# A change to a kernel

A Trainium2 kernel in raw Bass. Each change is traced through the code before it is run; then its result is given, and at the end why.

## The inputs

From the reference program:

~~~python
D_MODEL = 1024
BATCH = 1
SEQ = 512
DEPTH = 2
DEC_BATCH = 8
DEC_SEQ = 1
PAST_LEN = 512
PAGE_SIZE = 128
DEPTH_A = DEPTH // 2
DEPTH_B = DEPTH - DEPTH_A
A_HEAD = 64
A_HEADS = D_MODEL // A_HEAD
LORA_DECAY = 64
LORA_AAA = 64
LORA_MV = 32
LORA_GATE = 160
LNX_EPS = 64e-5
WINDOWS = (128, 512, 2048)
DILATIONS = (1, 4, 16)
N_GROUPS_B = len(WINDOWS)
B_HEAD = 64
B_HEADS_PER_GROUP = D_MODEL // B_HEAD
B_KV_HEADS = 4
B_REP = B_HEADS_PER_GROUP // B_KV_HEADS
QBLOCK = 128
N_BUCKETS = 32
MAX_DISTANCE = 2048
MOE_GROUPS = 4
MOE_EXPERTS_PER_GROUP = 4
MOE_EXPERTS = MOE_GROUPS * MOE_EXPERTS_PER_GROUP
MOE_TOP_K = 2
MOE_HIDDEN = 512
ALPHA = (2.0 * DEPTH) ** 0.25
BETA = (8.0 * DEPTH) ** -0.25
LN_EPS = 1e-5
kernel_name = 'yoco_rwkv7_dilated_hmoe_step'
~~~

The reference program's inputs, by name, type and shape:

~~~text
x_prompt: float32 [1, 512, 1024]
x_sample: float32 [8, 1, 1024]
state_a_wkv: float32 [1, 8, 16, 64, 64]
state_a_shift: float32 [1, 8, 1024]
cache_kv_g0: float32 [8, 128, 2, 4, 64]
cache_kv_g1: float32 [8, 512, 2, 4, 64]
cache_kv_g2: float32 [8, 512, 2, 4, 64]
ln_g: float32 [2, 2, 1024]
ln_b: float32 [2, 2, 1024]
a_mu: float32 [1, 6, 1024]
a_w_rkv: float32 [1, 3, 1024, 1024]
a_w0: float32 [1, 1024]
a_w1: float32 [1, 1024, 64]
a_w2: float32 [1, 64, 1024]
a_a0: float32 [1, 1024]
a_a1: float32 [1, 1024, 64]
a_a2: float32 [1, 64, 1024]
a_v0: float32 [0, 1024]
a_v1: float32 [0, 1024, 32]
a_v2: float32 [0, 32, 1024]
a_g1: float32 [1, 1024, 160]
a_g2: float32 [1, 160, 1024]
a_k_k: float32 [1, 1024]
a_k_a: float32 [1, 1024]
a_r_k: float32 [1, 16, 64]
a_lnx_g: float32 [1, 1024]
a_lnx_b: float32 [1, 1024]
a_w_o: float32 [1, 1024, 1024]
b_w_kv: float32 [1024, 3, 2, 4, 64]
b_w_q: float32 [1, 1024, 3072]
b_w_o: float32 [1, 1024, 1024]
rel_bias: float32 [32, 48]
moe_w_gc: float32 [2, 1024, 4]
moe_b_gc: float32 [2, 4]
moe_w_gf: float32 [2, 1024, 4, 4]
moe_b_gf: float32 [2, 4, 4]
moe_w_gate: float32 [2, 16, 1024, 512]
moe_w_up: float32 [2, 16, 1024, 512]
moe_w_down: float32 [2, 16, 512, 1024]
~~~

## The kernel

This version passes the check below. Parts that the changes do not touch are left out, as marked.

~~~python
import math
from contextlib import ExitStack
import numpy as np
import concourse.bass as bass
from concourse import mybir
F32 = mybir.dt.float32
I32 = mybir.dt.int32
U32 = mybir.dt.uint32
ACT = mybir.ActivationFunctionType
ALU = mybir.AluOpType
AX = mybir.AxisListType.X
D = 1024
SEQ = 512
REQ = 8
ROWS = SEQ + REQ
TILES = 5
KT = D // 128
HALF = ROWS // 2
HEADS = 16
HD = 64
PAIRS = HEADS // 2
CHUNK = 64
CHUNKS = SEQ // CHUNK
EXPERTS = 16
GROUPS = 4
HIDDEN = 512
ALPHA = 4.0 ** 0.25
LN_EPS = 1e-5
LNX_EPS = 64e-5
KVH = 4
REP = 4
NEG = -1.0e30
DECAY = -math.exp(-0.5)
RING = 6
# ... lines 35 to 42 left out
def tile_rows(t):
    return 128 if t < 4 else REQ
RKV_END = 12
TIME_OUT_END = RKV_END + 4
MOE0_END = TIME_OUT_END + 6 * EXPERTS
KV_END = MOE0_END + 6
ATT_OUT_END = KV_END + 16
MOE1_END = ATT_OUT_END + 6 * EXPERTS
# ... lines 51 to 57 left out
        self.at, self.parts, self.n = {}, [], 0
    def add(self, name, a):
        full = np.zeros((128, a.shape[1]), np.float32)
        full[:a.shape[0]] = a
        self.at[name] = (self.n, a.shape[1])
        self.parts.append(full)
        self.n += a.shape[1]
# ... lines 65 to 81 left out
    own = [(0, True)] * 3
# ... lines 83 to 119 left out
class Core:
    def __init__(self, nc, stack, io):
        self.nc, self.io, self.stack = nc, io, stack
        self.names = 0
        self.layout = constants()
        self.banks = [stack.enter_context(nc.psum_tensor(f"bank{i}", [128, 512], F32)) for i in range(8)]
# ... lines 126 to 130 left out
        self.slot_free = nc.alloc_semaphore("weight_slot_free")
# ... lines 132 to 142 left out
        self.used = 0
    def sem(self, name):
        self.names += 1
        self.phase.append(self.nc.alloc_semaphore(f"{name}_{self.names}"))
        return self.phase[-1]
# ... lines 148 to 151 left out
    def sb(self, stack, name, shape, dt=F32):
        self.names += 1
        return stack.enter_context(self.nc.sbuf_tensor(f"{name}_{self.names}", shape, dt))
# ... lines 155 to 157 left out
    def c(self, name, rows=128):
        at, n = self.layout.at[name]
        return self.const[0:rows, at:at + n]
    def att(self, table, name, rows=128):
        layout, tile = table
        at, n = layout.at[name]
# ... lines 164 to 177 left out
    def take_chunk(self, pe):
        i = self.used
        pe.wait_ge(self.landed[self.slot_of[i]], self.lands_at[i])
        self.used += 1
        return self.slots[self.slot_of[i]]
def columns(w, at, n=256):
    return w.rearrange("(k p) n -> p k n", p=128)[:, :, at:at + n]
def as_k(n):
    return lambda slot: slot[:, 0:8 * n].rearrange("p (k n) -> p k n", k=8)
class Feed:
    def __init__(self, core, chunks):
        self.core, self.chunks = core, chunks
    def upto(self, sp, used_here, stop, pool=range(RING)):
        core = self.core
        while core.issued < stop and core.held_by[core.oldest(pool)] < core.used_at_block + used_here:
            view, src = self.chunks[core.issued]
            core.load_chunk(sp, view, src, pool)
def to_feature_major(core, rows, feats, feed=None, wait=None):
    nc, ps = core.nc, core.banks
    turned, copied = core.sem("turned"), core.sem("turn_copied")
    core.used_at_block = core.used
    with nc.Block() as block:
        @block.sync
        def _(sp):
            if feed:
                feed.upto(sp, 0, RKV_END)
        @block.tensor
        def _(pe):
            for b in range(2 * TILES):
                tile, half = divmod(b, 2)
                n = tile_rows(tile)
                if b >= 8:
                    pe.wait_ge(copied, b - 7)
                for q in range(4):
                    kt = 4 * half + q
                    ins = pe.transpose(ps[b % 8][:, q * 128:q * 128 + n], rows[0:n, tile, kt * 128:(kt + 1) * 128],
                                       core.c("ident")[0:n, 0:n])
                ins.then_inc(turned, 1)
        @block.vector
        def _(dve):
            for b in range(2 * TILES):
                tile, half = divmod(b, 2)
                n = tile_rows(tile)
                dve.wait_ge(turned, b + 1)
                src = ps[b % 8][:, :].rearrange("p (q t) -> p q t", q=4)[:, :, 0:n]
                dve.tensor_copy(feats[:, 4 * half:4 * half + 4, tile * 128:tile * 128 + n], src).then_inc(copied, 1)
def time_mix_projections(core, vecs, out, kk, feed, low_dram):
    nc, ps, io = core.nc, core.banks, core.io
    with ExitStack() as own:
# ... lines 227 to 233 left out
        order = ("r", "w", "a", "g", "k", "v")
# ... lines 235 to 237 left out
        second, low = room[:, 1040:1040 + D], room[:, 2064:2064 + ROWS]
        g1 = room[:, 2584:2584 + 1280].rearrange("p (k n) -> p k n", k=KT)
        low_ga, low_gb = room[:, 0:ROWS], room[0:32, ROWS:2 * ROWS]
        half = lambda h: slice(h * HALF, (h + 1) * HALF)
        pair = lambda job, h: ps[2 * (job % 4) + h]
        upper, lower = slice(0, 64), slice(64, 128)
        S = core.sem
        ident_in, x_in, shift_in, vectors_in = S("ident_landed"), [S(f"x_landed{t}") for t in range(TILES)], S("shift_landed"), S("vectors_landed")
        const_in, small_in = S("const_landed"), S("lowrank_weights_landed")
        turned, kept_lo, kept_hi, vec_turned, vec_kept, sh_turned = (
            S("x_turned"), S("x_copied_low"), S("x_copied_high"), S("vectors_turned"), S("vectors_copied"), S("shift_turned"))
        edge, delta_made, mixed, mix_used = S("delta_edge"), S("delta_made"), S("mix_ready"), S("mix_used")
        mm, ev = S("product_ready"), S("product_evacuated")
# ... lines 251 to 255 left out
        core.used_at_block = core.used
        with nc.Block() as block:
# ... lines 258 to 286 left out
            def _(pool):
                for l in range(2):
                    pool.dma_start(core.router[:, l, :, 0:4], io["moe_w_gc"][l].rearrange("(k p) g -> p k g", p=128)).then_inc(core.router_landed, 16)
                    pool.dma_start(core.router[:, l, :, 4:20], io["moe_w_gf"][l].rearrange("(k p) g e -> p k (g e)", p=128)).then_inc(core.router_landed, 16)
                    pool.dma_start(core.router_bias[:, l, 0:4], io["moe_b_gc"][l:l + 1].to_broadcast([128, 4])).then_inc(core.router_landed, 16)
                    pool.dma_start(core.router_bias[:, l, 4:20], io["moe_b_gf"][l:l + 1].rearrange("o g e -> o (g e)").to_broadcast([128, 16])).then_inc(core.router_landed, 16)
# ... lines 293 to 406 left out
                def turn(t):
                    n = tile_rows(t)
                    dve.wait_ge(turned, t + 1)
                    src = ps[2 * (t % 4)][:, :].rearrange("p (q t) -> p q t", q=4)[:, :, 0:n]
                    dve.tensor_copy(x[:, 0:4, t * 128:t * 128 + n], src).then_inc(kept_lo, 1)
# ... lines 412 to 470 left out
            def _(act):
                act.dma_start(vrows[0:48, :], io["a_mu"][0].rearrange("c (k p) -> (c k) p", p=128)).then_inc(vectors_in, 16)
                at = 48
                for name in ("a_w0", "a_a0", "a_k_k", "a_k_a", "a_r_k", "a_lnx_g", "a_lnx_b"):
                    src = io[name][0]
                    src = src.rearrange("(k a) b -> k (a b)", a=2) if name == "a_r_k" else src.rearrange("(k p) -> k p", p=128)
                    act.dma_start(vrows[at:at + 8, :], src).then_inc(vectors_in, 16)
                    at += 8
                for t in range(TILES):
                    n = tile_rows(t)
                    act.wait_ge(turned, t + 1)
                    src = ps[2 * (t % 4) + 1][:, :].rearrange("p (q t) -> p q t", q=4)[:, :, 0:n]
# ... lines 483 to 526 left out
def time_mix_chunks(core, f, kk):
    nc, ps, io = core.nc, core.banks, core.io
    QUADS = PAIRS // 2
    with ExitStack() as own:
# ... lines 531 to 551 left out
        PIECE = HD // 8
        st = [core.sb(own, f"state{i}", [128, PIECE, HD])[:, :, :] for i in range(2)]
# ... lines 554 to 566 left out
        S = core.sem
# ... lines 568 to 579 left out
        rows = (slice(0, 64), slice(64, 128))
        ident = core.c("ident")
        over = lambda name, shape: core.c(name).rearrange("p (o t) -> p o t", o=1).to_broadcast([128] + shape)
        over2 = lambda name: core.c(name).rearrange("p (o u t) -> p o u t", o=1, u=1).to_broadcast([128, QUADS, 2, CHUNK])
        at = lambda c: slice(c * CHUNK, (c + 1) * CHUNK)
# ... lines 585 to 592 left out
        with nc.Block() as block:
# ... lines 594 to 789 left out
                def add(k, l):
                    dve.wait_ge(d_ready, 5 * k + l)
                    for hp in range(2):
                        t = blocks(Tt[k % 2][:, :, hp], l, 1)
                        dve.tensor_tensor(t, t, packed(piece(hp, 256, 32), l), ALU.subtract).then_inc(tt_new, 1)
# ... lines 795 to 880 left out
            def _(act):
# ... lines 882 to 888 left out
                def copy_t(k, l):
                    act.wait_ge(t_turned, 5 * k + l)
                    src = ps[2][:, :].rearrange("p (q t) -> p q t", q=PAIRS)
# ... lines 892 to 923 left out
                def copy_vector(n):
                    act.wait_ge(vec_turned, n + 1)
                    for h in range(2):
                        act.activation(halves[2 * n + h][0:REQ], ps[5 + h][0:REQ, :], ACT.Exp if names[n][0] == "w" else ACT.Copy,
                                       scale=DECAY if names[n][0] == "w" else 1.0).then_inc(vec_copied, 1)
# ... lines 929 to 998 left out
        copied, stored = core.sem("state_copied"), core.sem("state_stored")
        back, turned = core.sem("step_y_landed"), core.sem("step_y_turned")
        with nc.Block() as block:
            @block.tensor
            def _(pe):
                for p in range(PAIRS):
                    ins = pe.transpose(ps[p // 4][0:64, (p % 4) * 128:(p % 4) * 128 + 128], M[:, p], core.c("ident"))
                ins.then_inc(done, 1)
                pe.wait_ge(back, 16)
                for kt in range(KT):
                    ins = pe.transpose(ps[2][:, kt * 8:kt * 8 + 8], yrows[:, kt * 128:(kt + 1) * 128], ident[0:REQ, 0:REQ])
                ins.then_inc(turned, 1)
            @block.vector
            def _(dve):
                dve.wait_ge(done, 1)
                for b in range(2):
                    ins = dve.tensor_copy(Sout[:, 4 * b:4 * b + 4], ps[b][0:64, :].rearrange("p (q s) -> p q s", q=4))
                    ins.then_inc(copied, 1)
                dve.wait_ge(turned, 1)
                dve.tensor_copy(f["w"][:, :, SEQ:ROWS], ps[2][:, 0:64].rearrange("p (k r) -> p k r", k=KT))
            @block.sync
            def _(sp):
                sp.dma_start(yrows, y_dram).then_inc(back, 16)
                sp.wait_ge(copied, 2)
                out = core.io["wkv_prompt"][0, 0].rearrange("h i j -> i h j")
                sp.dma_start(out, Sout.rearrange("i q (e j) -> i (q e) j", e=2)).then_inc(stored, 16)
                sp.wait_ge(stored, 16)
def time_mix_gate(core, vecs, f, kk, rows, feed, low_dram):
    nc, ps, io = core.nc, core.banks, core.io
    y, yc, root, r, k, v = f["w"], f["a"], kk, f["r"], f["k"], f["v"]
    with ExitStack() as own:
        g2a, g2b = core.sb(own, "g2a", [128, D])[:, :], core.sb(own, "g2b", [32, D])[:, :]
        low_a, low_b = core.sb(own, "low_a", [128, ROWS])[:, :], core.sb(own, "low_b", [32, ROWS])[:, :]
        half = lambda h: slice(h * HALF, (h + 1) * HALF)
        S = core.sem
        low_in, rows_in = S("gate_weights_landed"), S("rows_landed")
        scaled, product = S("r_scaled"), S("rk_product")
# ... lines 1036 to 1039 left out
        core.used_at_block = core.used
        with nc.Block() as block:
            @block.sync
            def _(sp):
                sp.dma_start(low_a, low_dram[0:128]).then_inc(low_in, 16)
                sp.dma_start(low_b, low_dram[128:160]).then_inc(low_in, 16)
                sp.dma_start(g2a, io["a_g2"][0, 0:128]).then_inc(low_in, 16)
                sp.dma_start(g2b, io["a_g2"][0, 128:160]).then_inc(low_in, 16)
                feed.upto(sp, 0, TIME_OUT_END)
                for t in range(4):
                    sp.dma_start(rows[:, t, :], io["x_prompt"][0, t * 128:(t + 1) * 128, :]).then_inc(rows_in, 16)
                sp.dma_start(rows[0:REQ, 4, :], io["x_sample"].rearrange("b s d -> (b s) d")).then_inc(rows_in, 16)
                sp.wait_ge(rows_in, 80)
            @block.gpsimd
            def _(pool):
                for kt in range(KT):
                    pool.tensor_tensor(r[:, kt], r[:, kt], vecs[:, 80 + kt:81 + kt].to_broadcast([128, ROWS]), ALU.mult).then_inc(scaled, 1)
                    pool.wait_ge(scaled, kt + 1)
                    pool.tensor_tensor(r[:, kt], r[:, kt], k[:, kt], ALU.mult).then_inc(product, 1)
            @block.tensor
            def _(pe):
# ... lines 1061 to 1080 left out
                def gate(kt):
# ... lines 1082 to 1089 left out
                    cols = slice(kt * 128, (kt + 1) * 128)
# ... lines 1091 to 1106 left out
            def _(act):
# ... lines 1108 to 1119 left out
                def roots(lo):
                    for kt in range(lo, lo + 4):
                        act.wait_ge(logged, kt + 1)
                        act.activation(root[:, kt], root[:, kt], ACT.Exp, scale=-0.5).then_inc(rooted, 1)
# ... lines 1124 to 1132 left out
            def _(dve):
                def weigh(kt):
                    dve.wait_ge(summed, kt + 1)
                    for h in range(2):
                        ins = dve.tensor_tensor(v[:, kt, half(h)], ps[2 + h][:, 0:HALF], v[:, kt, half(h)], ALU.mult)
                    ins.then_inc(bonus, 1)
                def finish(kt):
                    dve.wait_ge(rooted, kt + 1)
                    dve.scalar_tensor_tensor(yc[:, kt], yc[:, kt], vecs[:, 88 + kt:89 + kt], root[:, kt], ALU.mult, ALU.mult).then_inc(part, 1)
# ... lines 1142 to 1146 left out
                    for h in range(2):
                        ins = dve.tensor_tensor(y[:, kt, half(h)], ps[2 * gate_pair(kt) + h][:, 0:HALF], yc[:, kt, half(h)], ALU.mult)
                    ins.then_inc(done, 1)
                for kt in range(KT):
                    weigh(kt)
                    if kt >= 4:
# ... lines 1153 to 1204 stand in the diff
    with ExitStack() as own:
        gain = core.sb(own, "gain", [128, D])
        shift = core.sb(own, "shift", [128, D])
        stats = core.sb(own, "stats", [128, TILES, 2, 6])
        mv = core.sb(own, "mv", [128, TILES, 4])
        got, st, root = core.sem("norm_weights"), core.sem("norm_stats"), core.sem("norm_root")
        scaled, final, out = core.sem("norm_scaled"), core.sem("norm_final"), core.sem("norm_stored")
        ag = core.sem("norm_aggregated")
        if combine:
            plan, results = combine, core.expert_out
            pair = [core.sb(own, f"pair{t}", [128, 2, D]) for t in range(TILES)]
            gat, sums = [core.sem(f"pair_gathered{t}") for t in range(TILES)], core.sem("combine_sums")
        core.used_at_block = core.used
        with nc.Block() as block:
            @block.scalar
            def _(act):
                act.dma_start(gain[:, :], io["ln_g"][layer, which:which + 1, :].to_broadcast([128, D])).then_inc(got, 16)
                act.dma_start(shift[:, :], io["ln_b"][layer, which:which + 1, :].to_broadcast([128, D])).then_inc(got, 16)
                for t in range(TILES):
                    n = tile_rows(t)
                    act.wait_ge(ag, 2 * t + 2)
                    act.activation(mv[0:n, t, 2:3], mv[0:n, t, 3:4], ACT.Ln).then_inc(root, 1)
                    act.wait_ge(root, 2 * t + 1)
                    act.activation(mv[0:n, t, 2:3], mv[0:n, t, 2:3], ACT.Exp, scale=-0.5).then_inc(root, 1)
            @block.vector
            def _(dve):
                def statistics(t):
# ... lines 1232 to 1239 left out
                    for h in range(2):
                        dve.bn_stats(stats[0:n, t, h, :], rows[0:n, t, h * 512:(h + 1) * 512]).then_inc(st, 1)
                    dve.wait_ge(st, 2 * t + 2)
                    dve.bn_aggr(mv[0:n, t, 0:2], stats[0:n, t].rearrange("p a b -> p (a b)")).then_inc(ag, 1)
                    dve.wait_ge(ag, 2 * t + 1)
                    dve.tensor_scalar(mv[0:n, t, 3:4], mv[0:n, t, 1:2], LN_EPS, None, ALU.add).then_inc(ag, 1)
                def centre(t):
                    n = tile_rows(t)
                    if t == 0:
                        dve.wait_ge(got, 32)
                    dve.scalar_tensor_tensor(rows[0:n, t, :], rows[0:n, t, :], mv[0:n, t, 0:1], gain[0:n, :], ALU.subtract, ALU.mult).then_inc(scaled, 1)
                def normalise(t):
                    n = tile_rows(t)
                    dve.wait_ge(root, 2 * t + 2)
                    dve.wait_ge(scaled, t + 1)
                    dve.scalar_tensor_tensor(final_rows[0:n, t, :], rows[0:n, t, :], mv[0:n, t, 2:3], shift[0:n, :], ALU.mult, ALU.add).then_inc(final, 1)
# ... lines 1256 to 1266 left out
            def _(pool):
                if combine:
                    for t in range(TILES):
                        n = tile_rows(t)
                        for k in range(2):
                            pool.indirect_dma_start(out=pair[t][0:n, k, :], out_offset=None, in_=results,
                                                    in_offset=bass.IndirectOffsetOnAxis(ap=plan["slots"][0:n, k, t:t + 1], axis=0)).then_inc(gat[t], 16)
            @block.sync
            def _(sp):
                count = 0
                if then:
                    feed, stop = then
                    for t in range(TILES):
                        sp.wait_ge(gat[t], 32)
                    feed.upto(sp, 0, stop)
                for t in range(TILES):
                    sp.wait_ge(final, t + 1)
                    for dst in stores(t):
                        sp.dma_start(dst, final_rows[0:tile_rows(t), t, :]).then_inc(out, 16)
                        count += 16
                if count:
                    sp.wait_ge(out, count)
def query_chunk(w, g, a, b):
    views, parts = [], []
    for r in range(2):
        for nb in range(2):
            at = g * D + ((2 * a + nb) * REP + 2 * b + r) * HD
# ... lines 1294 to 1311 left out
def expert_layer(core, rows, x, layer, plan, feed, stop):
    nc, ps, io = core.nc, core.banks, core.io
    with ExitStack() as own:
        extra = core.sb(own, "ring_extra", [128, EXTRA, SLOT])
        core.slots = core.slots[0:RING] + [extra[:, i] for i in range(EXTRA)]
        every = range(RING + EXTRA)
        wr, br = core.router[:, layer], core.router_bias[:, layer]
# ... lines 1319 to 1323 left out
        at = core.sb(own, "at", [128, TILES, 16])
# ... lines 1325 to 1327 left out
        xe = [core.sb(own, f"xe{i}", [128, D]) for i in range(2)]
# ... lines 1329 to 1331 left out
        hT = core.sb(own, "hT", [128, SUBS, 128])
        lgT = xT[:, :, :].rearrange("p k t -> p (k t)")
        over = hid[:, :, :].rearrange("p u k -> p (u k)")[:, 0:112].rearrange("p (e k) -> p e k", e=16)
        ge = hT[:, :, :].rearrange("p u k -> p (u k)")[:, 0:16 * SPILLS].rearrange("p (w e) -> p w e", e=16)
# ... lines 1336 to 1342 stand in the diff
        gu, sd, gd, hd = core.sem("gate_up"), core.sem("sigmoid"), core.sem("gated"), core.sem("hidden")
        ht, hc = core.sem("hidden_turned"), core.sem("hidden_copied")
        yd, yc, ys = core.sem("down"), core.sem("down_copied"), [core.sem(f"down_stored{i}") for i in range(2)]
        v = {n: core.sem("spill_" + n) for n in ("x_turned", "x_copied", "gate_up", "sigmoid", "gated", "hidden",
                                                 "turned", "h_copied", "down", "y_copied", "stored", "slot_free", "x_landed", "passed")}
        v_landed = [core.sem(f"spill_weights_landed{j}") for j in range(2)]
        core.used_at_block = core.used
# ... lines 1350 to 1354 left out
        with nc.Block() as block:
            @block.vector
            def _(dve):
# ... lines 1358 to 1360 left out
                    if name:
                        steps[name] = count["n"]
                    dve.wait_ge(d, count["n"])
                def by_tile(a):
# ... lines 1365 to 1375 stand in the diff
                step(dve.tensor_reduce(L[:, 0:4, :], ps[2][:, :].rearrange("p (t g c) -> p t c g", t=4, g=4)[:, :, 0:20, :], AX, ALU.add))
                dve.wait_ge(lt, 2)
                step(dve.tensor_reduce(L[0:REQ, 4, :], ps[3][0:REQ, 0:128].rearrange("p (g c) -> p c g", g=4)[:, 0:20, :], AX, ALU.add))
                dve.wait_ge(core.router_landed, 16 * 8)
# ... lines 1380 to 1384 left out
                step(dve.tensor_tensor(g[:, :, :, 1], Lg, s[:, :, 0:1].to_broadcast([128, TILES, 4]), ALU.subtract), "group_logits")
                step(dve.scalar_tensor_tensor(g[:, :, :, 0], g[:, :, :, 1], 0.0, rank4, ALU.is_ge, ALU.mult))
                step(dve.tensor_reduce(s[:, :, 1:2], g[:, :, :, 0], AX, ALU.max))
                step(dve.tensor_tensor(g[:, :, :, 0], g[:, :, :, 0], s[:, :, 1:2].to_broadcast([128, TILES, 4]), ALU.is_lt))
                other = g[:, :, :, 0:1].to_broadcast([128, TILES, 4, 4])
# ... lines 1390 to 1454 left out
                with dve.Fori(0, SPILLS) as i:
                    with dve.If(i < n):
# ... lines 1457 to 1465 left out
                        for u in range(2):
                            dve.wait_ge(v["turned"], 2 * i + u + 1)
# ... lines 1468 to 1477 left out
            def _(sp):
# ... lines 1479 to 1482 left out
                half = lambda slot, m: slot[:, 1024 * m:1024 * m + 1024].rearrange("p (k n) -> p k n", k=2)
                sp.wait_ge(d, steps["plan"])
                n = spills(sp)
                with sp.Fori(0, SPILLS) as i:
                    with sp.If(i < n):
                        e = sp.value_load(plan["expert"][0:1, bass.ds(i, 1)], min_val=0, max_val=EXPERTS - 1)
                        pick = lambda w: w[bass.ds(e, 1)].rearrange("o p k n -> (o p) k n")
                        for j in range(4):
                            sp.wait_ge(v["slot_free"], 6 * i + j + 1)
                            sp.dma_start(half(v_ring[j % 2], 0), pick(gate)[:, 2 * j:2 * j + 2]).then_inc(v_landed[j % 2], 16)
                            sp.dma_start(half(v_ring[j % 2], 1), pick(up)[:, 2 * j:2 * j + 2]).then_inc(v_landed[j % 2], 16)
# ... lines 1494 to 1497 left out
                        for j in range(2):
                            sp.wait_ge(v["slot_free"], 6 * i + 4 + j + 1)
                            sp.dma_start(v_ring[j].rearrange("p (k n) -> p k n", k=2), pick(down)[:, 2 * j:2 * j + 2]).then_inc(v_landed[j], 16)
# ... lines 1501 to 1511 stand in the diff
                act.activation(g[:, :, :, 2], g[:, :, :, 1], ACT.Exp).then_inc(ex, 1)
                act.wait_ge(d, steps["pair_logit"])
                act.activation(s[:, :, 7:8], s[:, :, 5:6], ACT.Exp).then_inc(ex, 1)
# ... lines 1515 to 1518 left out
                with act.Fori(0, SPILLS) as i:
                    with act.If(i < n):
# ... lines 1521 to 1524 left out
                        for u in range(2):
                            act.wait_ge(v["down"], 2 * i + u + 1)
                            act.activation(v_y[:, u], ps[3 + u][:, 0:256], ACT.Copy).then_inc(v["y_copied"], 1)
# ... lines 1528 to 1538 left out
                def results(e):
                    if e >= 2:
                        act.wait_ge(ys[e % 2], 64 * (e // 2))
                    for u in range(SUBS):
                        i = SUBS * e + u
                        act.wait_ge(yd, i + 1)
                        act.activation(yo[e % 2][:, u], ps[3 + i % 2][:, 0:256], ACT.Copy).then_inc(yc, 1)
# ... lines 1546 to 1553 left out
                        results(e - 1)
                for b in range(2):
                    act.wait_ge(ys[b], 64 * (EXPERTS // 2))
                act.wait_ge(v["stored"], 64 * n + 64)
# ... lines 1558 to 1574 stand in the diff
                        for q in range(4):
                            ins = pe.matmul(ps[h][32 * q:32 * q + 32, 0:HALF], wr[:, 2 * q + j, :], x[:, 2 * q + j, h * HALF:(h + 1) * HALF],
                                            start=j == 0, stop=j == 1)
                    ins.then_inc(lg, 1)
                pe.wait_ge(lgc, 2)
                for t in range(TILES):
                    n = tile_rows(t)
                    ins = pe.transpose(ps[2 + t // 4][0:n, (t % 4) * 128:(t % 4) * 128 + 128], lgT[:, t * 128:t * 128 + n], core.c("ident"))
# ... lines 1583 to 1595 left out
                def turn_hidden(e, u):
# ... lines 1597 to 1600 left out
                    pe.transpose(ps[7][:, 128 * u:128 * u + 128], hid[:, u], core.c("ident")).then_inc(ht, 1)
                pe.sem_inc(v["x_turned"], 1)
                pe.sem_inc(v["slot_free"], 2)
                pe.wait_ge(d, steps["plan"])
                n = spills(pe)
                with pe.Fori(0, SPILLS) as i:
                    with pe.If(i < n):
# ... lines 1608 to 1612 left out
                        for j in range(4):
# ... lines 1614 to 1621 left out
                            pe.drain().then_inc(v["slot_free"], 1)
                        for u in range(2):
                            pe.wait_ge(v["hidden"], 2 * i + u + 1)
                            pe.transpose(ps[turned_in[u]][:, 0:128], hid[:, u], core.c("ident")).then_inc(v["turned"], 1)
# ... lines 1626 to 1683 left out
            def _(pool):
                for k in range(2):
                    pool.wait_ge(d, steps[f"slots{k}"])
                    for t in range(TILES):
                        n = tile_rows(t)
                        pool.indirect_dma_start(out=core.expert_in, out_offset=bass.IndirectOffsetOnAxis(ap=plan["slots"][0:n, k, t:t + 1], axis=0),
                                                in_=rows[0:n, t, :], in_offset=None).then_inc(scat, 16)
                pool.wait_ge(scat, 16 * 2 * TILES)
                for e in range(EXPERTS):
                    if e >= 2:
                        pool.wait_ge(xt, 2 * (e - 2) + 2)
                    pool.dma_start(xe[e % 2][0:CAP, :], core.expert_in[CAP * e:CAP * e + CAP, :]).then_inc(xl[e % 2], 16)
        core.slots = core.slots[0:RING]
# ... lines 1697 to 1701 left out
        norm_rows(core, rows, layer, 1, stores, plan, then=(feed, next_stop))
def shared_kv(core, x, feed, kF, v0, vcl, bias):
    nc, ps, io = core.nc, core.banks, core.io
    outs = (io["kv_g0_prompt"], io["kv_g1_prompt"], io["kv_g2_prompt"])
    souts = (io["kv_g0_sample"], io["kv_g1_sample"], io["kv_g2_sample"])
    core.used_at_block = core.used
    with ExitStack() as own:
        kv = core.sb(own, "kv", [128, TILES, 1536])
        mm, ev, tr, tc = core.sem("kv_product"), core.sem("kv_copied"), core.sem("k_turned"), core.sem("k_copied")
        st, vl = core.sem("kv_stored"), core.sem("v_landed")
        req, req_added = core.sem("kv_request_product"), core.sem("kv_request_added")
        with nc.Block() as block:
            @block.gpsimd
            def _(pool):
                bias.store(pool)
            @block.sync
            def _(sp):
                feed.upto(sp, 6, KV_END)
                feed.upto(sp, 6, KV_END + 2, range(2))
                sp.wait_ge(st, 16 * 12)
                for g in range(2):
                    for c in range(4):
                        src = outs[1 + g][0].rearrange("(i c) s n d -> c i s (n d)", c=4)[c, :, 1, :]
                        sp.dma_start(vcl[:, g, c, :], src).then_inc(vl, 16)
                sp.wait_ge(vl, 128)
# ... lines 1727 to 1755 left out
            def _(act):
# ... lines 1757 to 1762 left out
                for g in range(3):
                    for t in range(TILES):
                        if g == 0 and t < 3:
                            continue
                        src = kv[0:tile_rows(t), t, g * 512:(g + 1) * 512]
                        if t == 4:
                            dst = souts[g].rearrange("r o s n d -> r (o s n d)")
                        else:
                            at = 0 if g == 0 else t * 128
# ... lines 1772 to 1793 left out
class BiasTables:
    def __init__(self, core, ac, rel):
        self.core, self.ac, self.rel = core, ac, rel
# ... lines 1797 to 1807 left out
        for g, (lo, hi, _) in enumerate(self.parts):
# ... lines 1809 to 1813 left out
        for g, (lo, hi, _) in enumerate(self.parts):
            dve.tensor_copy(self.v[:, lo:hi], self.core.banks[g][0:HEADS, 0:hi - lo])
    def store(self, pool):
        for g, (lo, hi, _) in enumerate(self.parts):
            src = self.v[:, lo:hi].rearrange("h (o x) -> h o x", o=1).to_broadcast([HEADS, 32, hi - lo])
# ... lines 1819 to 1831 left out
def decode_and_prompt_attention(core, ac, qF, kF, v0, vcl, rel, bias, z, feed, rows):
    nc, ps, io = core.nc, core.banks, core.io
# ... lines 1834 to 1836 left out
    core.used_at_block = core.used
    by_row = lambda slot: slot.rearrange("p (r c) -> p r c", r=REQ)
    KT = core.slots[2].rearrange("p (j k) -> p j k", j=16)
# ... lines 1840 to 1843 left out
    with ExitStack() as own:
# ... lines 1845 to 1856 left out
        mm, ev = core.sem("q_product"), core.sem("q_copied")
        kl, vl = [core.sem(f"keys_landed{g}") for g in range(3)], [core.sem(f"values_landed{g}") for g in range(3)]
        spread, blank, bp, bt = core.sem("rel_spread"), core.sem("masked_q_blank"), core.sem("dec_bias"), core.sem("dec_bias_copied")
        kt, kc, qb, sr = core.sem("keys_turned"), core.sem("keys_copied"), core.sem("masked_q"), core.sem("dec_scores")
# ... lines 1861 to 1864 left out
        tu, pc, od, zc, back = core.sem("turned"), core.sem("turned_copied"), core.sem("out_ready"), core.sem("out_kept"), core.sem("rows_back")
        with nc.Block() as block:
            @block.sync
            def _(sp):
                for g in range(3):
                    src = caches[g].rearrange("r (k e) s n d -> e k r s (n d)", e=(1, 4, 16)[g])[0, :, :, 0, :]
# ... lines 1871 to 1886 left out
            def _(pool):
                for g in range(3):
                    src = caches[g].rearrange("r (k e) s n d -> e k r s (n d)", e=(1, 4, 16)[g])[0, :, :, 1, :]
                    pool.wait_ge(kt, (4, 8, 9)[g])
                    pool.dma_start(values[g][0:nk[g], :, :], src).then_inc(vl[g], 16)
                for g in range(3):
                    own_v = souts[g][:, 0, 1].rearrange("r n d -> r (n d)").rearrange("r (o c) -> r o c", o=1).to_broadcast([REQ, REQ, 256])
                    pool.dma_start(values[2][32 + REQ * g:32 + REQ * g + REQ, :, :], own_v).then_inc(vl[2], 16)
            @block.tensor
            def _(pe):
# ... lines 1897 to 1960 left out
                def turn(p):
# ... lines 1962 to 1976 left out
                def out(p):
# ... lines 1978 to 1981 left out
                    for s in range(2):
                        pe.wait_ge(pc, 2 * p + s + 1)
                        n = 2 * a + s
                        cols = slice(64 * n, 64 * n + 64)
# ... lines 1986 to 2038 left out
            def _(dve):
# ... lines 2040 to 2046 left out
                def mask_queries(g):
                    dve.wait_ge(ev, 8 * g + 8)
                    src = qF[:, :, g, 4 * SEQ:4 * ROWS].rearrange("p a (r c) -> p a r c", r=REQ)
                    dve.tensor_copy(qm[:, :, :].rearrange("p a (r x) -> p a r x", r=REQ)[:, :, :, 0:4], src).then_inc(qb, 1)
                def soften(p):
                    a, c, j = pairs[p]
                    lo, w, at = 128 if j == 0 else 0, 32 * (j + 1), bias.far_at[j]
# ... lines 2054 to 2070 left out
                def scale(p):
# ... lines 2072 to 2077 left out
                def keep(p):
                    a, c, j = pairs[p]
                    dve.wait_ge(od, p + 1)
                    dst = z[:, 4 * a:4 * a + 4, c + 128 * j:c + 128 * j + 128:4].rearrange("p (s h) i -> p s i h", s=2)
                    dve.tensor_copy(dst, ps[6][:, 0:128].rearrange("p (s i h) -> p s i h", s=2, i=32)).then_inc(zc, 1)
# ... lines 2083 to 2133 left out
            def _(act):
# ... lines 2135 to 2144 left out
                for job in range(24):
# ... lines 2146 to 2149 left out
                    for h in range(2):
                        src = ps[2 * (job % 3) + h]
                        act.activation(by_class[:, :, 2 * h:2 * h + 2], src[:, 0:256].rearrange("p (j i c) -> p c j i", j=2, c=4), ACT.Copy, scale=HD ** -0.5)
                    act.activation(own_rows, src[:, 256:264], ACT.Copy, scale=HD ** -0.5).then_inc(ev, 1)
                for k in range(-2, P):
# ... lines 2155 to 2161 left out
                    if k == 1:
                        act.wait_ge(rs, 1)
                        act.activation(Ar[:, :], Ar[:, :], ACT.Exp, bias=mr[:, 0:1], scale=-1.0, accum_out=mr[:, 1:2]).then_inc(rx, 1)
def attention(core, x, feed, rows):
    nc, io = core.nc, core.io
    with ExitStack() as s1:
# ... lines 2168 to 2175 left out
        got, one, made = core.sem("attention_constants_landed"), core.sem("one_row"), core.sem("bias_product")
        with ExitStack() as s2:
            bias.place_vectors(s2)
            with nc.Block() as block:
                @block.sync
                def _(sp):
                    sp.dma_start(ac[1][:, :], io["att_const"]).then_inc(got, 16)
                    sp.dma_start(rel[0:32, :, :], io["rel_bias"].rearrange("b (g h) -> b g h", g=3)).then_inc(got, 16)
                @block.tensor
                def _(pe):
                    pe.wait_ge(got, 32)
                    pe.wait_ge(one, 1)
                    bias.products(pe, made)
                @block.vector
                def _(dve):
                    dve.memset(rel[32:33, :, :], 1.0).then_inc(one, 1)
                    bias.evacuate(dve, made)
            shared_kv(core, x, feed, kF, v0, vcl, bias)
        decode_and_prompt_attention(core, ac, qF, kF, v0, vcl, rel, bias, x, feed, rows)
OUTS = [
    ("y_prompt", (1, SEQ, D)), ("y_sample", (REQ, 1, D)),
    ("wkv_prompt", (1, 1, HEADS, HD, HD)), ("shift_prompt", (1, 1, D)),
    ("kv_g0_prompt", (1, 128, 2, KVH, HD)), ("kv_g1_prompt", (1, SEQ, 2, KVH, HD)), ("kv_g2_prompt", (1, SEQ, 2, KVH, HD)),
    ("wkv_sample", (1, REQ, HEADS, HD, HD)), ("shift_sample", (1, REQ, D)),
    ("kv_g0_sample", (REQ, 1, 2, KVH, HD)), ("kv_g1_sample", (REQ, 1, 2, KVH, HD)), ("kv_g2_sample", (REQ, 1, 2, KVH, HD)),
]
def program(nc, io):
    with ExitStack() as st:
        core = Core(nc, st, io)
        vecs = core.sb(st, "vecs", [128, 104])
        low = nc.sbuf_base
        kvw = io["b_w_kv"].rearrange("d g s n h -> d (g s n h)")
        chunks = [(as_k(256), columns(io["a_w_rkv"][0, j], 256 * q)) for j in (0, 1, 2) for q in range(4)]
        chunks += [(as_k(256), columns(io["a_w_o"][0], 256 * q)) for q in range(4)]
        chunks += expert_chunks(io, 0)
        chunks += [(as_k(256), columns(kvw, 256 * q)) for q in range(6)]
        chunks += [query_chunk(io["b_w_q"][0], g, a, b) for g in range(3) for a in range(2) for b in range(2)]
        chunks += [(as_k(256), columns(io["b_w_o"][0], 256 * q)) for q in range(4)]
        chunks += expert_chunks(io, 1)
# ... lines 2215 to 2220 stand in the diff
                kk = core.sb(s2, "kk", [128, KT, ROWS])
                low_dram = core.dram("gate_low", [160, ROWS])
                time_mix_projections(core, vecs, f, kk, feed, low_dram)
                core.next_phase()
                time_mix_chunks(core, f, kk)
# ... lines 2226 to 2233 stand in the diff
        with ExitStack() as s1:
            core.sb(s1, "rows_fence", [128, TILES, D])
            rows = home
            moe(core, rows, x, 0, to_table, feed, MOE0_END, KV_END)
            to_feature_major(core, rows, x)
            core.next_phase()
        rows = nc.alloc_sbuf_tensor_at("rows_again", [128, TILES, D], F32, offset=nc.sbuf_base)
        with ExitStack() as s1:
# ... lines 2242 to 2249 stand in the diff
            core.next_phase()
_INS = ["x_prompt", "x_sample", "state_a_wkv", "state_a_shift", "cache_kv_g0", "cache_kv_g1", "cache_kv_g2",
        "ln_g", "ln_b", "a_mu", "a_w_rkv", "a_w0", "a_w1", "a_w2", "a_a0", "a_a1", "a_a2", "a_g1", "a_g2",
        "a_k_k", "a_k_a", "a_r_k", "a_lnx_g", "a_lnx_b", "a_w_o", "b_w_kv", "b_w_q", "b_w_o", "rel_bias",
# ... lines 2254 to 2258 left out
    arrays, io = {}, {}
# ... lines 2260 to 2264 left out
        io[name] = nc.dram_tensor(f"in_{name}", a.shape, mybir.dt.from_np(a.dtype), kind="ExternalInput").ap()
    for name, shape in OUTS:
        io[name] = nc.dram_tensor(f"out_{name}", shape, F32, kind="ExternalOutput").ap()
# ... lines 2268 to 2270 left out
~~~

## The check

Each version is built for the chip and then run in the instruction-level simulator with its race detector on. The run must end, and the outputs must be finite and agree with the reference within bounds. A version can fail by a data race, a semaphore race, a deadlock, NaN or inf, wrong values, a read of memory that it has not written, or a refusal by the build. The simulator fills memory that was never written with NaN and refuses most reads of bytes that still belong to an earlier tile.

## Change 1, to the kernel above

~~~diff
--- before.py
+++ after.py
@@ -1153,52 +1153,121 @@
                         finish(kt - 4)
                 for kt in range(4, KT):
                     finish(kt)
-def request_products(pe, bank, x, w):
+def request_products(pe, bank, x, w, at=0):
     for half in range(2):
         for g in range(4):
             kt = 4 * half + g
-            ins = pe.matmul(bank[32 * g:32 * g + REQ, 0:256], x[:, kt, SEQ:ROWS], w[:, kt, :], start=half == 0, stop=half == 1)
+            ins = pe.matmul(bank[32 * g:32 * g + REQ, at:at + 256], x[:, kt, SEQ:ROWS], w[:, kt, :], start=half == 0, stop=half == 1)
     return ins
-def output_rows(core, z, rows, feed, stop):
-    nc, ps = core.nc, core.banks
-    mm, ev = core.sem("out_product"), core.sem("out_added")
-    req, req_added = core.sem("request_product"), core.sem("request_added")
-    core.used_at_block = core.used
-    with nc.Block() as block:
-        @block.sync
-        def _(sp):
-            feed.upto(sp, 4, stop)
-        @block.tensor
-        def _(pe):
-            job = 0
-            for q in range(4):
-                w = as_k(256)(core.take_chunk(pe))
+def output_norm(core, z, rows, layer, feed, stop, final_rows, x):
+    nc, ps, io = core.nc, core.banks, core.io
+    order = (4, 0, 1, 2, 3)
+    with ExitStack() as own:
+        gain, shift = core.sb(own, "gain", [128, D]), core.sb(own, "shift", [128, D])
+        stats, mv = core.sb(own, "stats", [128, TILES, 2, 6]), core.sb(own, "mv", [128, TILES, 4])
+        S = core.sem
+        mm, added, req, req_added = S("out_product"), S("out_added"), S("request_product"), S("request_added")
+        got, st, ag, root = S("norm_weights"), S("norm_stats"), S("norm_aggregated"), S("norm_root")
+        scaled, final, turned, kept = S("norm_scaled"), S("norm_final"), S("rows_turned"), S("turned_kept")
+        half = lambda h: slice(512 * h, 512 * h + 512)
+        core.used_at_block = core.used
+        with nc.Block() as block:
+            @block.sync
+            def _(sp):
+                feed.upto(sp, 4, stop)
+            @block.tensor
+            def _(pe):
+                def turn(i):
+                    t = order[i]
+                    n = tile_rows(t)
+                    pe.wait_ge(final, i + 1)
+                    if i:
+                        pe.wait_ge(kept, 2 * i)
+                    for kt in range(KT):
+                        ins = pe.transpose(ps[6 + kt // 4][:, (kt % 4) * 128:(kt % 4) * 128 + n], final_rows[0:n, t, kt * 128:(kt + 1) * 128],
+                                           core.c("ident")[0:n, 0:n])
+                        if kt % 4 == 3:
+                            ins.then_inc(turned, 1)
+                w = [as_k(256)(core.take_chunk(pe)) for _ in range(4)]
+                for q in range(4):
+                    request_products(pe, ps[4 + q // 2], z, w[q], 256 * (q % 2)).then_inc(req, 1)
                 for t in range(4):
-                    if job >= 6:
-                        pe.wait_ge(ev, job - 5)
-                    for kt in range(KT):
-                        ins = pe.matmul(ps[job % 6][:, 0:256], z[:, kt, t * 128:(t + 1) * 128], w[:, kt, :], start=kt == 0, stop=kt == KT - 1)
-                    ins.then_inc(mm, 1)
-                    job += 1
-                if q >= 2:
-                    pe.wait_ge(req_added, 4 * (q - 1))
-                request_products(pe, ps[6 + q % 2], z, w).then_inc(req, 1)
-                pe.drain().then_inc(core.slot_free, 1)
-        @block.vector
-        def _(dve):
-            for q in range(4):
-                cols = slice(q * 256, (q + 1) * 256)
+                    if t >= 2:
+                        pe.wait_ge(added, 2 * (t - 1))
+                    for q in range(4):
+                        at = 256 * (q % 2)
+                        for kt in range(KT):
+                            ins = pe.matmul(ps[2 * (t % 2) + q // 2][:, at:at + 256], z[:, kt, t * 128:(t + 1) * 128], w[q][:, kt, :],
+                                            start=kt == 0, stop=kt == KT - 1)
+                        if q % 2:
+                            ins.then_inc(mm, 1)
+                    if t == 3:
+                        pe.drain().then_inc(core.slot_free, 4)
+                    turn(t)
+                turn(4)
+            @block.vector
+            def _(dve):
+                def add_requests():
+                    for h in range(2):
+                        dve.wait_ge(req, 2 * h + 2)
+                        r = rows[0:REQ, 4, half(h)]
+                        dve.scalar_tensor_tensor(r, r, ALPHA, ps[4 + h][0:REQ, :], ALU.mult, ALU.add).then_inc(req_added, 1)
+                        for g in range(1, 4):
+                            dve.wait_ge(req_added, 4 * h + g)
+                            dve.tensor_tensor(r, r, ps[4 + h][32 * g:32 * g + REQ, :], ALU.add).then_inc(req_added, 1)
+                        dve.wait_ge(req_added, 4 * h + 4)
+                        dve.bn_stats(stats[0:REQ, 4, h, :], r).then_inc(st, 1)
+                def add(t):
+                    for h in range(2):
+                        dve.wait_ge(mm, 2 * t + h + 1)
+                        r = rows[:, t, half(h)]
+                        dve.scalar_tensor_tensor(r, r, ALPHA, ps[2 * (t % 2) + h][:, :], ALU.mult, ALU.add).then_inc(added, 1)
+                        dve.wait_ge(added, 2 * t + h + 1)
+                        dve.bn_stats(stats[:, t, h, :], r).then_inc(st, 1)
+                def normalise(i):
+                    t = order[i]
+                    n = tile_rows(t)
+                    dve.wait_ge(st, 2 * i + 2)
+                    dve.bn_aggr(mv[0:n, t, 0:2], stats[0:n, t].rearrange("p a b -> p (a b)")).then_inc(ag, 1)
+                    dve.wait_ge(ag, 2 * i + 1)
+                    dve.tensor_scalar(mv[0:n, t, 3:4], mv[0:n, t, 1:2], LN_EPS, None, ALU.add).then_inc(ag, 1)
+                    if i == 0:
+                        dve.wait_ge(got, 32)
+                    r = rows[0:n, t, :]
+                    dve.scalar_tensor_tensor(r, r, mv[0:n, t, 0:1], gain[0:n, :], ALU.subtract, ALU.mult).then_inc(scaled, 1)
+                    dve.wait_ge(root, 2 * i + 2)
+                    dve.wait_ge(scaled, i + 1)
+                    dve.scalar_tensor_tensor(final_rows[0:n, t, :], r, mv[0:n, t, 2:3], shift[0:n, :], ALU.mult, ALU.add).then_inc(final, 1)
+                add_requests()
+                normalise(0)
                 for t in range(4):
-                    job = 4 * q + t
-                    dve.wait_ge(mm, job + 1)
-                    r = rows[:, t, cols]
-                    dve.scalar_tensor_tensor(r, r, ALPHA, ps[job % 6][:, 0:256], ALU.mult, ALU.add).then_inc(ev, 1)
-                dve.wait_ge(req, q + 1)
-                r = rows[0:REQ, 4, cols]
-                dve.scalar_tensor_tensor(r, r, ALPHA, ps[6 + q % 2][0:REQ, 0:256], ALU.mult, ALU.add).then_inc(req_added, 1)
-                for g in range(1, 4):
-                    dve.wait_ge(req_added, 4 * q + g)
-                    dve.tensor_tensor(r, r, ps[6 + q % 2][32 * g:32 * g + REQ, 0:256], ALU.add).then_inc(req_added, 1)
+                    add(t)
+                    normalise(t + 1)
+                dve.wait_ge(turned, 9)
+                dve.tensor_copy(x[:, 0:4, 3 * 128:4 * 128], ps[6][:, :].rearrange("p (q t) -> p q t", q=4)).then_inc(kept, 1)
+            @block.scalar
+            def _(act):
+                def roots(i):
+                    t = order[i]
+                    n = tile_rows(t)
+                    act.wait_ge(ag, 2 * i + 2)
+                    act.activation(mv[0:n, t, 2:3], mv[0:n, t, 3:4], ACT.Ln).then_inc(root, 1)
+                    act.wait_ge(root, 2 * i + 1)
+                    act.activation(mv[0:n, t, 2:3], mv[0:n, t, 2:3], ACT.Exp, scale=-0.5).then_inc(root, 1)
+                def keep(i, h):
+                    t = order[i]
+                    n = tile_rows(t)
+                    act.wait_ge(turned, 2 * i + h + 1)
+                    src = ps[6 + h][:, :].rearrange("p (q t) -> p q t", q=4)[:, :, 0:n]
+                    act.activation(x[:, 4 * h:4 * h + 4, t * 128:t * 128 + n], src, ACT.Copy).then_inc(kept, 1)
+                act.dma_start(gain[:, :], io["ln_g"][layer, 0:1, :].to_broadcast([128, D])).then_inc(got, 16)
+                act.dma_start(shift[:, :], io["ln_b"][layer, 0:1, :].to_broadcast([128, D])).then_inc(got, 16)
+                roots(0)
+                for i in range(1, TILES):
+                    keep(i - 1, 0)
+                    keep(i - 1, 1)
+                    roots(i)
+                keep(4, 1)
 def norm_rows(core, rows, layer, which, stores, combine=None, final_rows=None, then=None):
     nc, io = core.nc, core.io
     final_rows = rows if final_rows is None else final_rows
@@ -1336,7 +1405,6 @@
         yo = [core.sb(own, f"yo{i}", [128, SUBS, 256]) for i in range(2)]
         v_x, v_y = core.sb(own, "spill_x", [128, D]), core.sb(own, "spill_y", [128, 2, 256])
         v_ring = [core.sb(own, f"spill_ring{i}", [128, SLOT]) for i in range(2)]
-        turned, copied = core.sem("turned"), core.sem("turn_copied")
         lg, lgc, lt = core.sem("logits"), core.sem("logits_copied"), core.sem("logits_turned")
         d, ex, rk, scat = core.sem("route_dve"), core.sem("route_exp"), core.sem("ranks"), core.sem("rows_scattered")
         xl, xt, xc = [core.sem(f"expert_rows_landed{i}") for i in range(2)], core.sem("x_turned"), core.sem("x_copied")
@@ -1365,11 +1433,6 @@
                     return a.rearrange("p (o e) -> p o e", o=1).to_broadcast([128, TILES, a.shape[1]])
                 step(dve.memset(L[:, 4, :], 0.0))
                 step(dve.memset(at[:, 0, :], 0.0))
-                for b in range(0, 2 * TILES, 2):
-                    tile, n = b // 2, tile_rows(b // 2)
-                    dve.wait_ge(turned, b + 1)
-                    src = ps[b % 8][:, :].rearrange("p (q t) -> p q t", q=4)[:, :, 0:n]
-                    dve.tensor_copy(x[:, 0:4, tile * 128:tile * 128 + n], src).then_inc(copied, 1)
                 dve.wait_ge(lg, 1)
                 dve.tensor_copy(lgT[:, 0:HALF], ps[0][:, 0:HALF]).then_inc(lgc, 1)
                 dve.wait_ge(lt, 1)
@@ -1501,11 +1564,6 @@
                 feed.upto(sp, 6 * EXPERTS, stop, every)
             @block.scalar
             def _(act):
-                for b in range(1, 2 * TILES, 2):
-                    tile, n = b // 2, tile_rows(b // 2)
-                    act.wait_ge(turned, b + 1)
-                    src = ps[b % 8][:, :].rearrange("p (q t) -> p q t", q=4)[:, :, 0:n]
-                    act.activation(x[:, 4:8, tile * 128:tile * 128 + n], src, ACT.Copy).then_inc(copied, 1)
                 act.wait_ge(lg, 2)
                 act.activation(lgT[:, HALF:ROWS], ps[1][:, 0:HALF], ACT.Copy).then_inc(lgc, 1)
                 act.wait_ge(d, steps["group_logits"])
@@ -1558,17 +1616,6 @@
                 act.sem_inc(v["passed"], 1)
             @block.tensor
             def _(pe):
-                for b in range(2 * TILES):
-                    tile, half = divmod(b, 2)
-                    n = tile_rows(tile)
-                    if b >= 8:
-                        pe.wait_ge(copied, b)
-                    for q in range(4):
-                        kt = 4 * half + q
-                        ins = pe.transpose(ps[b % 8][:, q * 128:q * 128 + n], rows[0:n, tile, kt * 128:(kt + 1) * 128],
-                                           core.c("ident")[0:n, 0:n])
-                    ins.then_inc(turned, 1)
-                pe.wait_ge(copied, 2 * TILES)
                 pe.wait_ge(core.router_landed, 16 * 8)
                 for h in range(2):
                     for j in range(2):
@@ -2215,6 +2262,7 @@
         assert len(chunks) == MOE1_END
         feed = Feed(core, chunks)
         home = nc.alloc_sbuf_tensor_at("rows_home", [128, TILES, D], F32, offset=low + 4 * KT * ROWS)
+        early = nc.alloc_sbuf_tensor_at("x_early", [128, KT, ROWS], F32, offset=low)
         with ExitStack() as s1:
             f = {n: core.sb(s1, n, [128, KT, ROWS]) for n in "rkvaw"}
             with ExitStack() as s2:
@@ -2226,8 +2274,7 @@
                 core.next_phase()
                 rows = core.sb(s2, "rows", [128, TILES, D])
                 time_mix_gate(core, vecs, f, kk, rows, feed, low_dram)
-                output_rows(core, f["w"], rows, feed, MOE0_END)
-                norm_rows(core, rows, 0, 0, lambda t: [], final_rows=home)
+                output_norm(core, f["w"], rows, 0, feed, MOE0_END, home, early)
                 core.next_phase()
         to_table = lambda t: [core.table[t * 128:t * 128 + tile_rows(t), :]]
         x = core.sb(st, "x", [128, KT, ROWS])
@@ -2242,8 +2289,7 @@
             attention(core, x, feed, rows)
             core.sb(s1, "rows_fence", [128, TILES, D])
             core.next_phase()
-            output_rows(core, x, rows, feed, MOE1_END)
-            norm_rows(core, rows, 1, 0, lambda t: [])
+            output_norm(core, x, rows, 1, feed, MOE1_END, rows, x)
             core.next_phase()
             yp, ys = io["y_prompt"][0], io["y_sample"].rearrange("r o d -> r (o d)")
             moe(core, rows, x, 1, lambda t: [yp[t * 128:(t + 1) * 128, :] if t < 4 else ys], feed, MOE1_END, MOE1_END)
~~~

### Trace

1. The diff, hunk by hunk.
 - `request_products` gains `at`; it now writes `bank[32g:32g+8, at:at+256]`.
 - `output_rows` becomes `output_norm`: banks 0-3 take the prompt products, 4-5 the requests, 6-7 the transposes. It has twelve phase semaphores, and own buffers gain, shift, stats and mv.
 - `expert_layer` loses `turned` and `copied`, its DVE and ACT copies into x, and the PE transposes with the final `copied` wait.
 - `program` gains `early` ("x_early") at `low`, and both call pairs become `output_norm`.

2. Request products. For q=0..3 the bank is `ps[4 + q // 2]` and the column is 0 or 256. In quadrant g, kt=g starts and kt=4+g accumulates. Does the start at column 256 spoil columns 0:256? By the Trainium skill's PSUM page, `first_mm` clears the written bits over bank and quadrant but not the data. The column-0 group has had both its matmuls by then, so nothing of it accumulates later. The four interleaved groups sit in different quadrants. DVE waits `req` 2 for bank 4 and `req` 4 for bank 5, so PE and DVE never share a bank here.

3. `add_requests` counts. For h=0, `req_added` goes to 1, then waits 1,2,3 raise it to 4, and the wait for 4 precedes bn_stats. For h=1 the waits are 5,6,7,8. Every in-place sum on r is ordered. Each instruction takes one PSUM operand; partitions 32g are as in the removed code. bn_stats over 512 columns matches `norm_rows`.

4. Prompt products. At t=0, q=0,1 fill bank 0 and `mm` becomes 1; q=2,3 fill bank 1 and `mm` becomes 2. t=1 uses banks 2 and 3. t=2 returns to bank 0 after `added` >= 2, meaning both reads by add(0); t=3 waits for 4. add(t) waits for `mm` 2t+1 and 2t+2, which match. Each 256-column group finishes its eight matmuls before the next start in its bank.

5. Could the engines form a cycle?
 - PE does t=0, then turn(0) wanting `final` 1. That comes from normalise(0), which needs `req` 4 and `root` 2, and roots(0) is the first ACT compute.
 - ACT then keeps turn(0) (`turned` 1, 2) and does roots(1) after `ag` 4. DVE has add(0) from `mm` 2 and sets `ag` 4 without needing roots(1).
 - PE t=1 has no `added` wait. turn(1) wants `final` 2 and `kept` 2, both reachable.
 - Middle: t=2 needs `added` 2, and turn(2) needs `final` 3 (after add(1), `mm` 4) and `kept` 4.
 - Last: t=3 needs `added` 4; turn(3) wants `final` 4 and `kept` 6; turn(4) wants `final` 5 and `kept` 8. ACT's keep(3) needs `turned` 8 from turn(3), then roots(4) needs `ag` 10 after `mm` 8.
 The chain only moves forward.

6. `kept` has two incrementing engines. Can DVE's increment satisfy a PE wait early? The largest wait is 8, exactly the eight ACT increments of keep(0..3). DVE increments only after `turned` 9, which turn(4) issues after that wait. No ambiguity. The final half copies read different banks, 6 for DVE and 7 for ACT, and write kt 0:4 and kt 4:8 of columns 384:512.

7. Normalisation orders. `st` waits 2,4,...,10 cover both halves before bn_aggr and before the centring overwrites r. `ag` 2i+1 orders mean and variance before tensor_scalar and centring. `root` 2i+2 and `scaled` i+1 precede the final instruction. gain and shift need `got` 32, waited for once at i=0. Every reader has its wait.

8. In the second call z and output x alias. Does a keep overwrite columns that a matmul still needs? keep(0) writes 512:520 after `turned`, which follows `final` 1 and hence `req` 4. keep(1) writes 0:128 after `final` 2 and hence `mm` 2; later matmuls read 128:512. keep(4) writes 384:512 after `mm` 8. Semaphores carry each order from PE to ACT.

9. Weight slots. Four chunks are held at once out of RING=6 and released by `pe.drain().then_inc(core.slot_free, 4)` after all t=3 matmuls. In call one, `feed.upto(sp, 0, TIME_OUT_END)` already asked for chunks 12-15. For call two SP issues the output weights in chunk order into oldest slots, whose holders precede them, so four fit without a release from this block. The SP waits are in `load_chunk`, left out. A jump by 4 meets each of the four thresholds only after the drain. Is a compute increment above 1 legal? The Trainium skill's overview gives "compute semaphores by 1"; `pe.sem_inc(v["slot_free"], 2)` is an existing larger step, though by another instruction. That leaves a small build risk.

10. Space. The new own buffers equal those `norm_rows` allocated at the same stack depth, apart from nothing large; the fixed-address tensors reserve no stack.

11. `early` is [128, 8, 520] fp32, 16640 bytes at `low`, the bytes of f["r"], dead after the gate's block. home begins at low+16640 and ends at low+37120, inside k and v. z is f["w"] at low+66560. No overlap with z, home, rows or vecs.

12. Who writes x before `moe(core, rows, x, 0, ...)` reads it? The writes go through "x_early"; the read goes through `core.sb(st, "x", ...)`, allocated after s1 closes. Since `low = nc.sbuf_base` was taken right before f, and f, kk and rows are unwound, x takes address `low`, same shape. home at low+4*KT*ROWS under `rows_fence` already depends on this placement. All 520 columns and eight kt are written: columns 512:520, then 0:384, by ACT, and 384:512 by DVE and ACT. Would a name-based ownership check object? Raw allocations here name fixed bytes, and the last writer of every byte is the intended data; the printed lines show no release or refill between. This is a residual risk, not a shown failure.

13. `expert_layer` after removal. The router matmuls read x straight away; the previous Block's end stands where `copied` 10 stood. The remaining first waits are `lg` 1, `lg` 2 and `router_landed` 128, and their producers stay. Banks 0 and 1 have no earlier users in this block now. No printed line still uses the removed names.

14. Weighing: counts, banks, aliasing and liveness all close. The riskiest new access is the first router read of x at `low`, closed by `early` at `offset=low` and the full set of keeps. The forecast is a pass, with doubt on that cross-name read and the increment of 4.

Verdict before the run: it passes the check (chance of passing: 75 in 100).

### Result

The version read memory that it had not written, or went out of bounds.

~~~text
RuntimeError: Attempt to read data for sbuf tensor x_172 (id: 59) accessed memory that's potentially conflicting with
  - x_early_50 (line 2265, 
~~~

## Trying a fix

The message, cut after "(line 2265,", says a read of "x_172" met bytes that still belong to "x_early_50"; 2265 is the line `early = nc.alloc_sbuf_tensor_at(...)`. The first `output_norm` stores its copies through `early`. Then `x = core.sb(st, "x", ...)` gets the same address, `low`, and `moe(core, rows, x, 0, ...)` reads it. The change removed the copies in `expert_layer` that wrote x first, so no write through the new tensor precedes the router's read. Step 12 raised this and dismissed it. The repair has to make writer and reader the same tensor. Passing `early` to this call does that, as `home` already does for the rows; x stays as the reservation, and `to_feature_major` writes it before its next reader.

~~~diff
--- before.py
+++ after.py
@@ -2282,5 +2282,5 @@
             core.sb(s1, "rows_fence", [128, TILES, D])
             rows = home
-            moe(core, rows, x, 0, to_table, feed, MOE0_END, KV_END)
+            moe(core, rows, early, 0, to_table, feed, MOE0_END, KV_END)
             to_feature_major(core, rows, x)
             core.next_phase()
~~~

The first router and expert matmuls now read through `early`, whose 520 columns and eight `kt` were all written through it. `to_feature_major` rewrites the whole of x afterwards, so later reads find bytes of x, and the second `output_norm` uses x on both sides. No count or space total moves. The left-out body of `moe` likely only passes x on. A value fault or race beyond the first read could still show, but the trace's counts close. Chance of passing: 87 in 100.

The patched version passed the check.

The pass confirms the diagnosis: reading through `early` satisfies ownership. The program does what it did, at the same addresses, with no order added or overlap given up, so the patch only quiets the check; it was not run on a chip. "dismissed it" is too strong: step 12 left "a residual risk". "The first router and expert matmuls" is false of the experts, whose rows come from `core.expert_in`. That `moe` "likely only passes x on" guessed at left-out lines.

## Why change 1 failed

The deciding rule is the check's own: the simulator "refuses most reads of bytes that still belong to an earlier tile", whatever data they hold. Before the change, the `tensor_copy` and `activation` lines in `expert_layer` wrote x under its own name ahead of the router matmuls. The first reader is likely such a matmul, since the message names no instruction.

Checker only, by the code: the bytes at `low` hold all 520 columns of all eight feature tiles, written before the block ends. A chip, not run, would read them by address.

The trace in hindsight. Step 12 went wrong. It asked the right question, "Would a name-based ownership check object?", and answered it with "Raw allocations here name fixed bytes, and the last writer of every byte is the intended data". That answers by the data in the bytes, while the stated check goes by the tile that owns them. It left the point as "a residual risk, not a shown failure".

It also cited `home` for the placement, which holds for the address. It missed what the printed code does there with the handle: `core.sb(s1, "rows_fence", ...)` only reserves room and `rows = home` reuses the writing handle. For x, the failing version passed the new tensor to the reader. Step 13 took up the removal of the copies in `expert_layer` but checked waits, banks and leftover names, not which handle now writes x. Step 14 called the read closed by the offset and the full set of keeps, yet kept a doubt on it.

Steps 6, 8 and 11, on the `kept` counts, the aliased columns and the byte offsets, hold. The doubt about `then_inc(core.slot_free, 4)` is no fault for this check: the patched version keeps that line and passes.

To carry over. When a change fills a buffer through one tensor and a second tensor covers the same bytes, check that the reader uses the handle that was written last; this simulator refuses most reads through the second tensor until the bytes are written through it, as `to_feature_major` does for x.
